# A change to a kernel

A Trainium2 kernel in raw Bass. Each change is traced through the code before it is run; then its result is given, and at the end why.

## The inputs

From the reference program:

~~~python
D_MODEL = 1024
BATCH = 1
SEQ = 512
DEPTH = 1
GRID_W = 64
PLE_DIM = 256
ATT_HEADS = 8
ATT_KV_HEADS = 2
HEAD_DIM = 128
Q_BLOCK = 128
ROPE_THETA = 10000.0
DN_HEADS = 8
DN_DK = 128
DN_DV = 128
CONV_K = 5
CHUNK = 64
EPS = 1e-6
ATT_W = ATT_HEADS * HEAD_DIM
KV_W = ATT_KV_HEADS * HEAD_DIM
DN_KW = DN_HEADS * DN_DK
DN_VW = DN_HEADS * DN_DV
IN_SIZES = (ATT_W, KV_W, KV_W, ATT_W,
            DN_KW, DN_KW, DN_VW, 2 * DN_HEADS, 2 * DN_HEADS, DN_VW,
            D_MODEL, D_MODEL)
IN_W = ATT_W + 2 * KV_W + ATT_W + 2 * DN_KW + DN_VW + 4 * DN_HEADS + DN_VW + 2 * D_MODEL
CTX_LEN = 256
GLA_HEADS = 4
GLA_DK = 64
GLA_DV = 128
GLA_WIDTH = GLA_HEADS * GLA_DV
GATE_RANK = 16
GATE_NORMALIZER = 16.0
POOL_WINDOWS = (2, 4, 8, 16)
POOL_GROUP = 128
POOL_WIDTH = POOL_GROUP * len(POOL_WINDOWS)
MIX_WIDTH = GLA_WIDTH + POOL_WIDTH
Q_COLS = GLA_HEADS * GLA_DK
K_COLS = GLA_HEADS * GLA_DK
V_COLS = GLA_WIDTH
G_COLS = GLA_WIDTH
A_COLS = 2 * GATE_RANK
OFF_K = Q_COLS
def setup_inputs(seed=0):
    out = dict(first_inputs(seed))
    for name, value in second_inputs(seed + 1).items():
        if name != "x":
            out[name + "_2"] = value
    return out
def setup_inputs(seed=0):
    import zlib
    import numpy as np
    out = dict(_drawn_inputs(seed))
    spreads = {}
    factors = {'q_norm': 7.639,
     'k_norm': 8.0,
     'ple_norm': 3.0,
     'norm1_g_2': 3.633,
     'b_decay_2': 3.991,
     'gla_norm_g_2': 23.201,
     'pool_scale_2': 15.747,
     'dn_norm': 5.037,
     'norm_post': 3.817,
     'norm2_g_2': 8.0}
    for name, (base, spread) in spreads.items():
        noise = np.random.default_rng([zlib.crc32(name.encode()), seed]).standard_normal(out[name].shape)
        drawn = base * np.exp(spread * noise) if base else spread * noise
        out[name] = __import__('jax').numpy.asarray(drawn.astype(out[name].dtype))
    for name, factor in factors.items():
        out[name] = (out[name] * factor).astype(out[name].dtype)
    return out
~~~

## The kernel

This version passes the check below. Parts that the changes do not touch are left out, as marked.

~~~python
import itertools
from contextlib import ExitStack
import numpy as np
import concourse.bass as bass
from concourse import mybir
F32 = mybir.dt.float32
U32 = mybir.dt.uint32
ALU = mybir.AluOpType
ACT = mybir.ActivationFunctionType
AXX = mybir.AxisListType.X
P = 128
SEQ, DM = 512, 1024
NT = SEQ // P
KC = DM // P
# ... lines 15 to 24 left out
H2, DK2, DV2 = 4, 64, 128
# ... lines 26 to 37 left out
WC = 256
CK = 64
NCK = SEQ // CK
C_ID, C_ONE, C_EPS = 0, 128, 256
C_SEL = C_EPS + 4
# ... lines 43 to 176 left out
        self.i, self.per, self.at = None, {}, None
# ... lines 178 to 182 left out
    def did(self, ins, sem=None, also=()):
        sem = self.chain if sem is None else sem
        ins.then_inc(sem, 1)
        self.raised[sem] = self.raised.get(sem, 0) + 1
        self.eng.wait_ge(sem, self.value(self.raised, sem))
        for s in also:
            self.raise_(s)
# ... lines 190 to 196 left out
    def need(self, sem, n=1):
        self.followed[sem] = self.followed.get(sem, 0) + n
        self.eng.wait_ge(sem, self.value(self.followed, sem))
# ... lines 200 to 208 left out
        self.at = (dict(self.raised), dict(self.followed))
# ... lines 210 to 212 left out
        for table, before in ((self.raised, self.at[0]), (self.followed, self.at[1])):
# ... lines 214 to 218 left out
def build(nc, a, out, dumps):
    ctx = ExitStack()
    with ctx:
        def sb(name, *shape):
            return ctx.enter_context(nc.sbuf_tensor(name, [P, *shape], F32))
        def sem(name):
            return ctx.enter_context(nc.semaphore(name))
        const = sb("const", C_N)
        ident = const[:, C_ID:C_ID + P]
# ... lines 228 to 238 left out
        fold = const[:, C_SEL:C_SEL + 32]
# ... lines 240 to 246 left out
        ss = small[:, 0:64]
# ... lines 248 to 263 left out
        top = [0]
        def at(off, *shape):
            n = int(np.prod(shape))
            assert off + n <= ARENA, (off, n)
            top[0] = off + n
            v = arena[:, off:off + n]
            if len(shape) == 1:
                return v
            names = "abcde"[:len(shape)]
            return v.rearrange(f"p ({' '.join(names)}) -> p {' '.join(names)}",
                               **{k: s for k, s in zip(names[1:], shape[1:])})
        K = 256
# ... lines 276 to 293 left out
        top[0] = B + 76 * K
# ... lines 295 to 325 left out
        top[0] = D + 16 * K
# ... lines 327 to 367 left out
        ctxt = at(B + 56 * K, NTC, DM)
        rowv = at(B + 80 * K, DM)
        rowv2 = at(top[0], DM)
        tmpB = at(top[0], 2, SEQ)
        junk = at(top[0], DM)
        xn = at(B + 16 * K, NT, DM)
# ... lines 374 to 376 left out
        g2T = at(B + 8 * K, H2, SEQ)
        catT = at(B + 16 * K, KC, SEQ)
# ... lines 379 to 385 left out
        la_at = top[0] = top[0] + DM
        la = at(top[0], NT + NTC, 512)
        G = top[0]
        pm = at(G, 2, NT, SEQ)
        pmT = at(top[0], 2, SEQ)
        top[0] = G + 2048
        kst_at = top[0]
        kst = at(top[0], NT + NTC, 512)
        sq4 = at(top[0], H2, SEQ)
        top[0] -= H2 * SEQ
# ... lines 396 to 403 left out
        scm01, scm23 = at(G, 4, SEQ), at(B + 66 * K, 4, SEQ)
        scm = [scm01[:, n] for n in range(4)] + [scm23[:, n] for n in range(4)]
# ... lines 406 to 410 left out
        zab = at(24 * K, 4, 512)
        rr = zab[:, 0]
        zabs = [zab[:, n] for n in range(4)] + [at(B + 16 * K, 2, 512)[:, n] for n in range(2)]
        x3 = x1
        x3n = at(B, NT, DM)
        h3T = h2T
        rowf = at(B + 16 * K, DM)
        rowg = at(B + 20 * K, DM)
        xg = at(B + 24 * K, 2, DM)
# ... lines 420 to 434 left out
        assert top[0] <= 24 * K
        lshift = at(ARENA - NG - NE, NG + NE)
        xe = at(24 * K, 2, KC, P)
        yb = at(0, 2, DM)
# ... lines 439 to 442 left out
        wout01 = at(top[0], 2, 2, DM)
# ... lines 444 to 446 left out
        ewt = at(top[0], NT, 2)
        slot_f = at(top[0], NT, 2)
        tmax = at(top[0], 16)
        turns_u = at(top[0], 2).bitcast(U32)
        index = at(top[0], ROUNDS * NP + 4).bitcast(U32)
        y_index = at(top[0], ROUNDS * NP).bitcast(U32)
# ... lines 453 to 459 stand in the diff
        win = [win01[:, 0], win01[:, 1], wslot01[:, :, :].rearrange("p a (c n) -> p (a c) n", n=2 * DE),
               at(Y, KC, 2 * DE), at(B, KC, 2 * DE), at(B + 32 * K, KC, 2 * DE)]
        top[0] = Y + KC * 2 * DE
        wout = [wout01[:, 0], wout01[:, 1], at(top[0], 2, DM), at(top[0], 2, DM)]
        assert top[0] <= after_ygat
        top[0] = after_ygat
# ... lines 466 to 468 left out
        wout += [at(top[0], 2, DM), at(16 * K, 2, DM)]
        dummy = const[:, 0:DM]
        wout_early = {(0, 0): gtrow[:, :], (0, 1): const[:, C_HEAD:C_HEAD + DM]}
# ... lines 472 to 484 left out
        def end_banks(t):
            return (psv, psv, pss, pss)[t][:, 2 * (t % 2):2 * (t % 2) + 2, :]
        def scratch(name, *shape):
            return nc.dram_tensor(name, list(shape), F32, kind="Internal").ap()
        xn_dram = scratch("xn_dram", SEQ + 1, DM)
        mix_dram = scratch("mix_dram", P * KC * SEQ)
        y_dram = scratch("y_dram", 2 * SEQ + 1, DM)
        x3_dram = scratch("x3_dram", SEQ, DM)
        gs_dram = scratch("gs_dram", 2, DM)
        psv = ctx.enter_context(nc.psum_tensor("psv", [P, 4, 512], F32))
        pss = ctx.enter_context(nc.psum_tensor("pss", [P, 4, 512], F32))
        names = """chain_v chain_s chain_p phase full_v free_v full_s free_s ld_const ld_vecs ld_rope
# ... lines 497 to 502 left out
            sprev_ready sc_ready o2_ready sq2_ready rt2_ready cat_ready x3_raw x3_ready h3_ready lg_ready
            lexp_ready ld_out half_win win_used wout_used ld_gs yb_ready hidT_ready sil_ready hid_ready out_ready picked_ready icol_ready rows_saved first_ready
# ... lines 505 to 531 left out
        slot_of, before, turn_of, last = [], [], [], {}
# ... lines 533 to 543 left out
        at_key = {key: n for n, (key, _, _, _) in enumerate(weights)}
        def slot_view(n):
            _, _, kc, m = weights[n]
# ... lines 547 to 555 left out
        assert FREED == 4 * HALF
# ... lines 557 to 580 left out
                steps.append(("ada_rows", i))
            if i in (5, 19):
                steps.append(("ada_turn", i))
        S_ATT = 2 + 1 + 8 + 4 + 8
        V_TURN = 9 + NT + 1 + 2
        score_job = {}
        for what, i in steps:
# ... lines 588 to 594 stand in the diff
        SEVEN = [("qkv", 0), ("qkv", 2), ("qkv", 4),
                 ("ga", 0), ("ga", 2), ("bra", 0), ("bra", 2),
                 ("dz", 0), ("dz", 2), ("gd", 0), ("gd", 2), ("brd", 0), ("brd", 2),
                 ("wo", 0), ("wo", 2), ("pleg", 0), ("pleg", 2),
                 ("kv2", 0), ("vp2", 0), ("g2", 0), ("qp2", 0)]
        V_ATT = V_TURN + NH * NT
        SEVEN_JOB = [2, 5, 8, V_ATT, V_ATT + 3, V_ATT + 6, V_ATT + 9, V_ON, V_ON + 3, V_ON + 14, V_ON + 17, V_ON + 20, V_ON + 23,
# ... lines 602 to 628 left out
        def chunk(q, x):
            c = NCK - 1 - q if x else q
            return slice(c * CK, (c + 1) * CK)
        HX = [slice(0, CK), slice(CK, P)]
        def off_block(g, x):
            lower = x == g
            i, j = (32, 0) if lower else (0, 32)
            return slice(x * CK + i, x * CK + i + 32), slice(x * CK + j, x * CK + j + 32), j, i
# ... lines 637 to 642 left out
        def spread(v, n=P):
            return v.unsqueeze(2).broadcast_to([P, v.shape[1], n])
        def over(v, m):
            return v.unsqueeze(1).broadcast_to([P, m, v.shape[1]])
        def by4(v):
            return v.rearrange("p (h n) -> p h n", h=4)
        S_NORM = 219
# ... lines 650 to 657 left out
        def state_at(d, m2, n):
            if n < 4:
                return swork[:, n % 2, d, m2, :]
# ... lines 661 to 663 left out
            return sprev[:, d, m2, 2 * t + u, :]
        def scale_rows(eng, L, V, g):
            for x in range(2):
                o = inv_N[HX[x], g, :, :]
                b = inv_b[HX[x], g, :]
                rows_ = b.unsqueeze(2).broadcast_to([CK, 32, 32]) if x == g else b.unsqueeze(1).broadcast_to([CK, 32, 32])
# ... lines 670 to 674 left out
        def eliminate(L, V, g, j):
            m, w = 31 - j, j + 1
            t = inv_p[g][:, 0:m * w].rearrange("p (i c) -> p i c", c=w)
            L.did(V.tensor_tensor(t, inv_N[:, g, j + 1:32, j:j + 1].broadcast_to([P, m, w]),
                                  inv_X[:, g, j:j + 1, 0:w].broadcast_to([P, m, w]), ALU.mult))
# ... lines 680 to 689 left out
        def _(pe):
            L = Lane(pe, None)
            jobs = {"v": 0, "s": 0}
# ... lines 693 to 695 left out
            def bank(r):
                n = jobs[r]
                if n >= 4:
                    pe.wait_ge(s["free_" + r], n - 3)
                jobs[r] += 1
                return banks[r][:, n % 4, :]
# ... lines 702 to 780 left out
            def turn_chunks(v):
# ... lines 782 to 785 left out
                m.then_inc(s["full_s"], 1)
# ... lines 787 to 790 left out
            def ada_rows():
# ... lines 792 to 797 left out
                m.then_inc(s["full_s"], 1)
                used("s", ("ada", ada[0]), ("ada", ada[0] + 1))
                ada[0] += 2
            def ada_turn():
# ... lines 802 to 806 left out
                m.then_inc(s["full_s"], 1)
# ... lines 808 to 815 left out
            m.then_inc(s["full_s"], 1)
# ... lines 817 to 820 left out
            m.then_inc(s["full_s"], 1)
# ... lines 822 to 835 left out
            strips(bank("s"), w, hT, SEQ).then_inc(s["full_s"], 1)
# ... lines 837 to 866 left out
            for what, i in steps:
                h, t = divmod(i, NT)
                if what == "scores":
                    mm(bank("s"), qkT[:, h, t * P:(t + 1) * P], qkT[:, NH + h // (NH // NKV), :], start=True,
                       stop=True).then_inc(s["full_s"], 1)
# ... lines 872 to 878 left out
                elif what == "head":
                    L.need(s["pT_ready"], NT)
                    kv = 1280 + (i // (NH // NKV)) * HD
                    product(bank("s"), [(atok[:, k, kv:kv + HD], pT[:, i % 2, k, :]) for k in range(NT)])\
                        .then_inc(s["full_s"], 1)
# ... lines 884 to 909 left out
            def off_first(n):
# ... lines 911 to 914 left out
                for h in range(NH):
                    for x in range(2):
                        ib, jb, jc, _ = off_block(g, x)
                        m = mm(o[jb, h * 32:(h + 1) * 32], dC[ib, h, jc:jc + 32], TTb[ib, g, q * 8 + h, :], start=True,
                               stop=True)
                m.then_inc(s["full_s"], 1)
            def off_second(n):
# ... lines 922 to 924 left out
                for h in range(NH):
                    for x in range(2):
                        _, jb, _, _ = off_block(g, x)
                        m = mm(o[jb, h * 32:(h + 1) * 32], T32[jb, g, q * 8 + h, :], dZ[jb, h, :], start=True, stop=True)
                m.then_inc(s["full_s"], 1)
# ... lines 930 to 937 left out
            def new_values(n, hg):
# ... lines 939 to 948 left out
                m.then_inc(s["full_s"], 1)
# ... lines 950 to 968 left out
            for j in range(24 + 2):
# ... lines 970 to 988 left out
                if 0 <= i < 16:
# ... lines 990 to 994 left out
                    m.then_inc(s["full_s"], 1)
# ... lines 996 to 1002 left out
                if j in KK_AT:
                    pe.wait_ge(s["silu_ready"], NH)
                    for q in KK_AT[j]:
# ... lines 1006 to 1010 left out
                        m.then_inc(s["full_s"], 1)
# ... lines 1012 to 1112 left out
            for g in range(4 + 1):
# ... lines 1114 to 1119 left out
                if g >= 1:
                    L.need(s["mT_ready"])
                    o = bank("s")
                    mm(o, wpool[:, g - 1, :], pmT[:, (g - 1) % 2, :], start=True, stop=True)\
                        .then_inc(s["full_s"], 1)
# ... lines 1125 to 1127 left out
            for d in range(2):
                for m2 in range(2):
                    col = d * 256 + m2 * P
# ... lines 1131 to 1133 left out
                    m.then_inc(s["full_s"], 1)
# ... lines 1135 to 1137 left out
                    m.then_inc(s["full_s"], 1)
            for t in range(NT + NTC):
# ... lines 1140 to 1143 left out
                m.then_inc(s["full_s"], 1)
            def gate_row(c0):
                o = bank("s")
                for c in range(4):
                    m = mm(o[:, c * P:(c + 1) * P], mod[:, 16 + c0 + c, 0:1].broadcast_to([P, P]), ident,
                           start=True, stop=True)
                m.then_inc(s["full_s"], 1)
            L.need(s["kst_ready"], NT + NTC)
            L.need(s["k2_ready"])
            for n in range(12):
                if n in (3, 5):
                    gate_row(0 if n == 3 else 4)
                if n == 9:
                    pe.wait_ge(s["ld_wrt"], 32)
                    o = bank("s")
                    product(o[:, 0:NG + NE], [(mod[:, 24 + c, 0:1].broadcast_to([P, P]), wrt[:, c, :])
                                              for c in range(KC)]).then_inc(s["full_s"], 1)
                for d in range(2):
                    t, u = chunk_at(d, n)
                    o = bank("v")
                    tok = slice(u * CH2, (u + 1) * CH2)
                    for m2 in range(2):
                        for hh in range(2):
                            h = 2 * m2 + hh
                            m = mm(o[HX[hh], m2 * P:(m2 + 1) * P], kst[tok, t, d * 256 + h * 64:d * 256 + (h + 1) * 64],
                                   v2[tok, t, h * P:(h + 1) * P], start=True, stop=True)
                    m.then_inc(s["full_v"], 1)
                if n % 2 == 0 and n < 2 * H2:
                    m2, d = divmod(n // 2, 2)
# ... lines 1173 to 1175 left out
                    for t in range(NT):
                        tk = slice(t * P, (t + 1) * P)
                        m = [mm(o[hh][:, tk], kb[HX[hh], d, m2, tk], qb[HX[hh], d, m2, tk], start=True, stop=True)
# ... lines 1179 to 1181 left out
            L.need(s["sc_ready"], 2 * H2)
            L.need(s["sprev_ready"])
            for m2 in range(2):
                o = [bank("s"), bank("s")]
                for d in range(2):
                    for hh in range(2):
                        h = 2 * m2 + hh
                        for t in range(NT):
                            tk = slice(t * P, (t + 1) * P)
                            mm(o[hh][:, tk], v2[:, t, h * P:(h + 1) * P], scm[2 * h + d][:, tk],
                               start=(d == 0 and t == 0), stop=False, skip_group_check=True)
                    for c in range(8):
                        ck = slice(c * CH2, (c + 1) * CH2)
                        m = [mm(o[hh][:, ck], sprev[HX[hh], d, m2, c, :], qb[HX[hh], d, m2, ck], start=False,
                                stop=(d == 1 and c == 7), skip_group_check=True) for hh in range(2)]
                for hh in range(2):
                    m[hh].then_inc(s["full_s"], 1)
            products_by["attention", 0] = jobs["s"]
            wo2 = [slot(("wo2", 0)), slot(("wo2", 1))] + wo23
# ... lines 1201 to 1204 left out
                for c in range(KC):
                    if c == KC // 2:
                        L.need(s["half_ready"])
                    m = mm(o[:, 0:NG + NE], h3T[:, c, t * P:(t + 1) * P], wrt[:, c, :], start=(c == 0),
                           stop=(c == KC - 1))
                m.then_inc(s["full_v"], 1)
# ... lines 1211 to 1242 stand in the diff
                if t == NT - 1:
                    used("v", ("wo2", 0), ("wo2", 1))
                turn_x3(t - 1)
                for b in range(2, 4):
                    token_tile("v", wo2[b], t, catT)
                if t == NT - 1:
# ... lines 1249 to 1268 left out
            for c0 in (0, 4):
                o = bank("s")
                for c in range(4):
                    m = mm(o[:, c * P:(c + 1) * P], mod[:, 40 + c0 + c, 0:1].broadcast_to([P, P]), ident,
                           start=True, stop=True)
                m.then_inc(s["full_s"], 1)
# ... lines 1275 to 1282 left out
            m.then_inc(s["full_s"], 1)
            def turn_xg(o, k, h):
                for c in range(4):
                    m = tr(o[:, c * P:(c + 1) * P], xg[:, k, h * 4 + c::KC], ident)
                m.then_inc(s["full_v"], 1)
            def first_half(o, k, w, freed, second_half_ready, before):
# ... lines 1289 to 1298 left out
                m.then_inc(s["full_s"], 1)
            def turn_hid(o, k, before):
                for c in range(2):
                    m = tr(o[:, c * P:(c + 1) * P], hid[:, k, c::2], ident)
                    if before and c == 0:
                        m.then_inc(s[before], 1)
                m.then_inc(s["full_s"], 1)
            def second_half(banks_, k, n, before):
                for c0, o in zip((0, 512), banks_):
                    for c in range(2):
                        for x in range(2):
                            m = mm(o[x * CAP:(x + 1) * CAP, :], hidT[:, k, c, x * CAP:(x + 1) * CAP],
                                   wout_home(n, x, c)[:, c0:c0 + 512], start=(c == 0), stop=(c == 1))
                            if before and c0 == c == x == 0:
                                m.then_inc(s[before], 1)
                    m.then_inc(s["full_v"], 1)
            assert jobs["s"] % 4 == S_MOE, jobs["s"]
            v0, s0 = jobs["v"], jobs["s"]
            rounds = rounds_of(pe)
            with pe.Fori(0, rounds) as r:
# ... lines 1319 to 1324 left out
                def sbank():
                    n = s0 + round_s[0]
                    round_s[0] += 1
                    pe.wait_ge(s["free_s"], r * (2 * NP) + (n - 3))
                    return pss[:, n % 4, :]
                def turn_pair(n):
                    k = n % 2
                    pe.wait_ge(s[f"xg_k{k}"], r * (HALF * 16) + 16 * (n // 2 + 1))
                    for h in range(2):
                        turn_xg(vbank(), k, h)
                def first(n, before, between=lambda: None):
# ... lines 1336 to 1400 left out
        def _(sp):
            issued = [0]
            def load(dst, src, name):
                sp.dma_start(dst, src).then_inc(s[name], 16)
            def stream_to(key):
                while True:
                    n = issued[0]
                    k, src, _, _ = weights[n]
# ... lines 1409 to 1415 left out
            def load_win(n, x, part=0, parts=1):
                k = n % RING
                c = slice(part * KC // parts, (part + 1) * KC // parts)
                sp.dma_start(win[2 * k + x][:, c, :], win_src[n, x][:, c, :]).then_inc(s["ld_win", k], 16)
            def load_win_halves(n):
                k = n % RING
                for h, signal in ((0, s["half_win"]), (1, s["ld_win", k])):
                    c = slice(h * KC // 2, (h + 1) * KC // 2)
                    for x in range(2):
                        sp.dma_start(win[2 * k + x][:, c, :], win_src[n, x][:, c, :]).then_inc(signal, 16)
            def load_wout(n, x):
                k = n % RING
                sp.dma_start(wout[2 * k + x], wout_src[n, x]).then_inc(s["ld_wout", k], 16)
            def load_wout_early(x, c):
                sp.dma_start(wout_early[x, c], wout_src[RING, x][:, c, :]).then_inc(s["ld_pm", 0], 16)
            def save(t):
                sp.wait_ge(s["x3_ready"], t + 1)
                sp.dma_start(xn_dram[t * P:(t + 1) * P, :], x3n[:, t, :]).then_inc(s["ld_tile", t], 16)
                sp.dma_start(x3_dram[t * P:(t + 1) * P, :], x3[:, t, :]).then_inc(s["ld_tile", t], 16)
            def third_pair(t):
                sp.wait_ge(s["ld_tile", t], 48)
                sp.wait_ge(s["half_ready"], 2 * NT + NTC + t + 1)
                for x in range(2):
                    load_win(2, x, t, NT)
# ... lines 1440 to 1443 left out
            load(const[:, C_HEAD:], a["c_masks"][:, C_HEAD:], "ld_const")
            load(rope, a["c_rope"], "ld_rope")
            load(qkn[:, 0, :], a["q_norm"].partition_broadcast(P), "ld_rope")
            load(qkn[:, 1, :], a["k_norm"].partition_broadcast(P), "ld_rope")
            load(gpar[:, 0, :], a["a_log"].rearrange("a d h -> a (d h)").partition_broadcast(P), "ld_res")
            load(gpar[:, 1, :], a["dt_bias"].rearrange("a d h -> a (d h)").partition_broadcast(P), "ld_res")
            stream_to(("qkv", 3))
            sp.wait_ge(s["zeroed"], 2)
            load(y_dram[0:2 * SEQ, :].rearrange("(p r) (h n) -> p (r h) n", p=P, h=2),
                 arow.rearrange("p a n -> p (a n)").unsqueeze(1).broadcast_to([P, 16, 2 * WC]), "rows_saved")
# ... lines 1454 to 1456 left out
            for t in range(NTC):
                load(ctxt[:, t, :], a["ctx_2"][0, t * P:(t + 1) * P, :], "ld_ctx")
            load(mixT.rearrange("p c n -> p (c n)"), mix_dram.rearrange("(p n) -> p n", p=P), "mix_kept")
            load(rowv, a["norm_post"].partition_broadcast(P), "ld_res")
            load(rowv2, a["ple_norm"].partition_broadcast(P), "ld_res")
            stream_to(("gd", 3))
            load(pinT, a["p_t"], "ld_p")
            stream_to(("brd", 3))
            for t in range(NT):
                load(x1[:, t, :], a["x"][0, t * P:(t + 1) * P, :], "ld_res")
            load(wa2, a["w_a2"].rearrange("p (c n) -> p c n", n=32), "ld_p")
            stream_to(("vp2", 1))
            await_stage(sp, 4)
            load(bdec, a["b_decay_2"].rearrange("a d k -> a (d k)").partition_broadcast(P), "ld_small")
# ... lines 1471 to 1474 left out
            load(wpool, a["w_pool_2"][0].rearrange("g c d -> c g d"), "ld_small")
# ... lines 1476 to 1478 left out
            for q in range(4):
                for d in range(2):
                    load(wdec[32 * q + RANK * d:32 * q + RANK * (d + 1), d * 256:(d + 1) * 256],
# ... lines 1482 to 1486 left out
            stream_to(("wo2", 1))
            sp.wait_ge(s["ld_gs"], 32)
            load(gsp[:, :, :], gs_dram.rearrange("a (p c) -> p a c", p=P), "ld_gs")
            load(wrt[:, :, 0:4], a["w_router_group_2"][0].rearrange("(c p) n -> p c n", p=P), "ld_wrt")
            load(wrt[:, :, 4:36], a["w_router_expert_2"][0].rearrange("(c p) n -> p c n", p=P), "ld_wrt")
            sp.wait_ge(s["kst_ready"], NT + NTC)
            load(wo23[0], wo23_src[0], "ld_small")
            sp.wait_ge(s["sprev_ready"], 1)
            load(wo23[1], wo23_src[1], "ld_small")
            sp.wait_ge(s["full_s"], products_by["attention", 0])
# ... lines 1497 to 1502 stand in the diff
            r, many = products_by["block", len(weights) - 1]
# ... lines 1504 to 1519 stand in the diff
            for x, c in wout_early:
                load_wout_early(x, c)
            load(rowf, a["final_norm_g_2"].rearrange("(a n) -> a n", a=1).partition_broadcast(P), "ld_rowf")
            sp.wait_ge(s["lexp_ready"], 4)
            sp.wait_ge(s["turns_ready"], 2)
            load_wout(2, 1)
            rounds = rounds_of(sp)
            with sp.Fori(0, rounds) as r:
                def next_win(n):
                    for part in range(pieces[n]):
# ... lines 1530 to 1532 left out
                        else:
                            for x in range(2):
                                load_win(n, x, part, pieces[n])
                def next_wout(n, used):
                    sp.wait_ge(s["wout_used"], r * NP + used)
                    for x in range(2):
                        if n != RING or (x, 0) not in wout_early:
                            load_wout(n, x)
# ... lines 1541 to 1549 left out
                with sp.If(r + 1 < rounds):
                    for x, c in wout_early:
                        load_wout_early(x, c)
                    for k in range(RING):
                        used = max(n for n in range(NP) if n % RING == k) + 1
                        sp.wait_ge(s["win_used"], r * FREED + freed_by[used - 1])
                        for part in range(pieces[k]):
                            for x in range(2):
                                load_win(k, x, part, pieces[k])
# ... lines 1559 to 1562 left out
            def x3_again(t):
                sp.dma_start(x3[:, t, :], x3_dram[t * P:(t + 1) * P, :]).then_inc(s["ld_tile", t], 16)
# ... lines 1565 to 1568 left out
            for t in READ:
                if t in READ[2:]:
                    x3_again(t)
                for k in range(2):
                    sp.dma_start(ygat[:, k, t, :], y_dram[k * SEQ + t * P:k * SEQ + (t + 1) * P, :])\
                        .then_inc(s["ld_tile", t], 16)
            for n, t in enumerate(END):
                sp.wait_ge(s["out_ready"], n + 1)
                sp.dma_start(out[0, t * P:(t + 1) * P, :], x3[:, t, :]).then_inc(s["ld_out"], 16)
# ... lines 1578 to 1581 left out
        def _(act):
            L = Lane(act, s["chain_s"])
            seen = [0]
            A = nc.scalar.activation
            def full():
                L.need(s["full_s"])
                seen[0] += 1
                return pss[:, (seen[0] - 1) % 4, :]
            def evict(dst, n, sig, func=ACT.Copy, **kw):
# ... lines 1591 to 1594 left out
                L.did(A(dst, src, func, **kw), s[sig] if sig else None, [s["free_s"]])
# ... lines 1596 to 1599 left out
            def ada_rows():
                b = full()
                if not ada[0]:
                    act.wait_ge(s["rows_saved"], 16)
                L.did(A(arow[:, ada[0] % 2, :], b[:, 0:WC], ACT.Copy), s["row_ready"], [s["free_s"]])
# ... lines 1605 to 1740 left out
            def off_first(n):
                g, _ = step_of(n)
                b = full()
                for x in range(2):
                    _, jb, _, _ = off_block(g, x)
                    L.did(A(dZ[jb, :, :], b[jb, 0:256].rearrange("p (h n) -> p h n", h=NH), ACT.Copy),
                          s["z_ready"] if x else None, [s["free_s"]] if x else [])
            def off_second(n):
                g, _ = step_of(n)
                act.wait_ge(s["tte_ready"], n + 1)
                b = full()
                for x in range(2):
                    _, jb, _, ic = off_block(g, x)
# ... lines 1754 to 1853 left out
            L.did(A(junk, mo[:, 0, :], ACT.Square, accum_out=ss[:, 0:1]), s["sums_ready"])
            root(ss[:, 0:NT])
            for t in range(NT):
                for c0 in (0, 512):
                    evict(et[:, t, c0:c0 + 512], 512, None)
            for t in range(NT):
                b = full()
                L.did(A(x1T[:, 4:8, t * P:(t + 1) * P], by4(b), ACT.Copy), None, [s["half_ready"], s["free_s"]])
# ... lines 1862 to 1872 left out
            def gated_squares(t):
                L.did(A(mo[:, t, :], et[:, t, :], ACT.Square, accum_out=ss[:, t:t + 1]), s["sums_ready"])
# ... lines 1875 to 1883 left out
            for t in range(NT):
                act.wait_ge(s["x1_ready"], NT + t + 1)
                L.did(A(sg[:, NT - 1, :], x1[:, t, :], ACT.Square, accum_out=ss[:, 32 + t:33 + t]))
                if t < 2:
                    context_value(t)
            L.did(A(ss[:, 32:32 + NT], ss[:, 32:32 + NT], ACT.Sqrt, bias=eps, scale=1.0 / DM), s["rs_out"])
# ... lines 1890 to 1895 left out
            corner_of(17, None, ACT.Copy, corner_c)
# ... lines 1897 to 1901 left out
            corner_of(18, None, ACT.Copy, corner_c)
# ... lines 1903 to 1908 left out
            corner_of(20, None, ACT.Copy, corner_c)
            for j in range(2):
                evict(q2T[:, j, :], SEQ, "k2_ready", ACT.Copy, scale=DK2 ** -0.5)
# ... lines 1912 to 1917 left out
            for g in range(4):
                b = full()
                L.did(A(catT[:, 4 + g, :], b, ACT.Copy, scale=cols[:, V_PS + g:V_PS + g + 1]), s["cat_ready"], [s["free_s"]])
            phase(5)
            for n in range(4):
                d, m2 = divmod(n, 2)
# ... lines 1924 to 1929 left out
                L.did(A(dec2[:, d, m2, 0:8], ends, ACT.Exp, scale=1.0 / GATE_NORM), s["bexp_ready"], [s["free_s"]])
                b = full()
                ends = b[:, 0:CTX].rearrange("p (c i) -> p c i", i=CH2)[:, :, CH2 - 1 if d == 0 else 0]
                L.did(A(dec2[:, d, m2, 8:12], ends, ACT.Exp, scale=1.0 / GATE_NORM), s["bexp_ready"], [s["free_s"]])
            for t in range(NT + NTC):
                evict(kst[:, t, :], 512, "kexp_ready", ACT.Exp, scale=1.0 / GATE_NORM)
            L.did(A(ss[:, 60:61], eps, ACT.Sqrt))
            for c0 in (0, 512):
# ... lines 1938 to 1950 stand in the diff
                    turned(h3T, t - 1, gain[:, 16:24], None)
                if t == NT - 1:
                    turned(h3T, t, gain[:, 16:24], None)
                root(ss[:, t:t + 1])
            L.need(s["lg_ready"])
            L.did(A(lexp, lexp, ACT.Exp), s["lexp_ready"])
            for c0 in (0, 512):
                evict(rowg[:, c0:c0 + 512], 512, "lexp_ready")
            b = full()
            L.did(A(row_f[:, NP:], b[:, NP:ROUNDS * NP], ACT.Copy), s["lexp_ready"], [s["free_s"]])
            q0 = seen[0]
            def silu_of(k, job):
                L.need(s["full_s"])
                L.need(s["sil_used"])
                L.did(A(sil[:, k, :], pss[:, (q0 + job) % 4, 0:DE], ACT.Silu), None, [s["sil_ready"]])
            def hid_turned(k, job):
                L.need(s["full_s"])
                L.did(A(hidT[:, k, :, :], pss[:, (q0 + job) % 4, 0:2 * P].rearrange("p (c n) -> p c n", c=2),
                        ACT.Copy), None, [s["hidT_ready"], s["free_s"]])
            raised = {s["sil_ready"]: NP, s["hidT_ready"]: NP, s["free_s"]: NP, s["chain_s"]: 2 * NP, s["mask_kept"]: 1}
            followed = {s["full_s"]: 2 * NP, s["sil_used"]: NP, s["mask_turned"]: 1}
            rounds = rounds_of(act)
            with act.Fori(0, rounds) as r:
# ... lines 1974 to 1982 left out
                L.did(A(mask_t.rearrange("p t n -> p (t n)"), pss[:, q0 % 4, :], ACT.Copy), s["mask_kept"])
# ... lines 1984 to 1988 left out
            def root_of(n):
# ... lines 1990 to 1993 left out
                else:
                    act.wait_ge(s["x3_ready"], NT + n + 1 - sum(u in FOLDED for u in END[:n]))
                    x = x3[:, t, :]
                L.did(A(ygat[:, 0, t, :], x, ACT.Square, accum_out=ss[:, t:t + 1]), s["sq_ready"])
                L.did(A(ss[:, t:t + 1], ss[:, t:t + 1], ACT.Sqrt, bias=eps, scale=1.0 / DM), s["rs_out"])
            root_of(0)
            for t in FOLDED:
                act.wait_ge(s["ld_tile", t], 96)
                for k in range(2):
                    ins = A(ygat[:, k, t, :], ygat[:, k, t, :], ACT.Copy, scale=ewt[:, t, k:k + 1])
# ... lines 2004 to 2007 left out
        def _(pool):
# ... lines 2009 to 2019 left out
            def diagonal(n):
# ... lines 2021 to 2024 left out
                src = TT32[:, g, q * 8:(q + 1) * 8, :].unsqueeze(2).broadcast_to([P, NH, 2, 32])
                m = diag32.rearrange("p (a n) -> p a n", a=2).unsqueeze(1).broadcast_to([P, NH, 2, 32])
# ... lines 2027 to 2086 left out
            pool.wait_ge(s["full_s"], score_job[6 * NT - 1] + 1)
# ... lines 2088 to 2173 left out
            def gather(k, rows_):
                nc.gpsimd.indirect_dma_start(
                    xg[:, k, :], None, xn_dram, bass.IndirectOffsetOnAxis(rows_, 0),
                    bounds_check=SEQ, oob_is_err=False).then_inc(s[f"xg_k{k}"], 16)
# ... lines 2178 to 2190 left out
            pool.wait_ge(s["rows_saved"], 16 * 2)
# ... lines 2192 to 2230 left out
            for k in range(2):
                pool.wait_ge(s[f"xg_k{k}"], last * 16 + 32)
                pool.wait_ge(s[f"st_y{k}"], last * 16 + (32 - 16 * k))
        @block.vector
        def _(dve):
            L = Lane(dve, s["chain_v"])
            seen = [0]
            V = nc.vector
            def full():
                L.need(s["full_v"])
                seen[0] += 1
                return psv[:, (seen[0] - 1) % 4, :]
# ... lines 2243 to 2245 left out
            def squares(v, dst, j):
                L.did(V.tensor_tensor_reduce(j, v, v, 1.0, 0.0, ALU.mult, ALU.add, dst))
# ... lines 2248 to 2251 left out
            def mul(o, x, y, *sig):
                L.did(V.tensor_tensor(o, x, y, ALU.mult), *sig)
# ... lines 2254 to 2360 left out
            for i in range(NH * NT + 1):
                if i < NH * NT:
                    dve.wait_ge(s["full_s"], score_job[i] + 1)
# ... lines 2364 to 2681 left out
            for t in (0, 1):
                gated_embedding(t, 1)
                squares(et[:, t, :], ss[:, t:t + 1], junk)
# ... lines 2685 to 2687 left out
            L.did(V.reciprocal(ss[:, 32:32 + NT], ss[:, 32:32 + NT]))
# ... lines 2689 to 2700 left out
            for c0, n in ((0, SEQ), (SEQ, CTX)):
                b = full()
                L.did(V.tensor_copy(a2T[:, c0:c0 + n], b[:, 0:n]), s["a2_ready"], [s["free_v"]])
# ... lines 2704 to 2715 left out
            for g in range(4):
                b = full()
                if g >= 2:
                    dve.wait_ge(s["cat_ready"], g - 1)
# ... lines 2720 to 2726 left out
            for n in range(4):
                d, m2 = divmod(n, 2)
                L.need(s["bexp_ready"], 2)
                mul(qb[:, d, m2, :], q2T[:, m2, :], eb[:, n % 2, :])
                mul(kb[:, d, m2, :], k2T[:, m2, :], enb[:, n % 2, :], s["qb_ready"])
            for t in range(NT + NTC):
                L.need(s["kexp_ready"])
                kv = kst[:, t, :].rearrange("p (d n) -> p d n", d=2)
                mul(kv, kv, k2[:, t, :].unsqueeze(1).broadcast_to([P, 2, 256]), s["kst_ready"])
            L.did(V.memset(swork[:, 0, :, :, :], 0.0))
            for n in range(12):
                for d in range(2):
# ... lines 2739 to 2743 left out
                    ins = [V.scalar_tensor_tensor(state_at(d, m2, n + 1), state_at(d, m2, n), dec2[:, d, m2, c:c + 1],
                                                  b[:, m2 * P:(m2 + 1) * P], ALU.mult, ALU.add) for m2 in range(2)]
# ... lines 2746 to 2750 left out
                if n % 2 == 0 and n < 2 * H2:
                    m2, d = divmod(n // 2, 2)
                    for hh in range(2):
                        b = full()
                        mul(by4(scm[2 * (2 * m2 + hh) + d]), by4(b), over(blk[d], 4), s["sc_ready"], [s["free_v"]])
            L.raise_(s["sprev_ready"])
            for h in range(H2):
                L.need(s["rt2_ready"])
# ... lines 2759 to 2768 stand in the diff
                turned(h3T, t, gain[:, 16:24], None, "h3_ready")
            def logits(t):
                b = full()
# ... lines 2772 to 2778 stand in the diff
                    if t and b2 == 2:
                        turned_x3(t - 1)
                    cs = slice(b2 * WC, (b2 + 1) * WC)
                    b = full()
                    mul(tmp, b[:, 0:WC], gtrow[:, cs], s["free_v"])
                    add(x1[:, t, cs], x1[:, t, cs], tmp, s["x3_raw"] if b2 == 3 else None)
                if t == NT - 1:
# ... lines 2786 to 2788 left out
                if t < NT - 1:
                    norm(t)
                    scale(x3n[:, t, :], x3[:, t, :], ss[:, t:t + 1], s["x3_ready"])
            turned_x3(NT - 1)
            norm(NT - 1)
            scale(x3n[:, NT - 1, :], x3[:, NT - 1, :], ss[:, NT - 1:NT], s["x3_ready"])
            iota = const[:, C_IOTA:C_IOTA + NE]
            rev = const[:, C_REV:C_REV + EPG]
            L.did(V.tensor_copy(ycol, spare.broadcast_to([P, 2])), s["index_ready"])
            scale(rthr, iota[:, 1:ROUNDS], float(CAP))
            logits(NT - 1)
            def along(v, m):
                return v.unsqueeze(2).broadcast_to([P, v.shape[1], m])
            def first_largest(hot, at_, v, most, tmp):
# ... lines 2803 to 2805 left out
                mul(tmp, tmp, over(rev[:, 0:n], NT))
                L.did(V.tensor_reduce(at_, tmp, AXX, ALU.max))
                L.did(V.tensor_tensor(hot, tmp, along(at_, n), ALU.is_ge))
            gmax, gat, e1, e2, at1, at2, den, _ = [rcol[:, k, :] for k in range(8)]
            ghot = rgrp[:, 1]
            first_largest(ghot, gat, lg[:, :, 0:NG], gmax, rgrp[:, 0])
            ghot_e = ghot.unsqueeze(3).broadcast_to([P, NT, NG, EPG])
            by_group = rexp.rearrange("p t (g e) -> p t g e", g=NG)
            mul(by_group, lg[:, :, 4:36].rearrange("p t (g e) -> p t g e", g=NG), ghot_e)
# ... lines 2815 to 2819 left out
            L.did(V.tensor_tensor(lexp[:, :, NG], e2, e1, ALU.subtract), s["lg_ready"])
            for k in range(2):
                o = pick[:, :, k, :].rearrange("p t (g e) -> p t g e", g=NG)
                mul(o, ghot_e, rhot[:, k].unsqueeze(2).broadcast_to([P, NT, NG, EPG]))
# ... lines 2824 to 2828 left out
            mul(rtok, pick, const[:, C_TOK:C_TOK + 2 * NT].rearrange("p (t k) -> p t k", k=2).unsqueeze(3)
                .broadcast_to([P, NT, 2, NE]))
# ... lines 2831 to 2834 left out
            L.did(V.reciprocal(ewt[:, :, 0], den))
            mul(ewt[:, :, 1], ewt[:, :, 0], e)
            b = full()
            place = b[:, 0:NT * NE].rearrange("p (t n) -> p t n", t=NT).unsqueeze(2).broadcast_to([P, NT, 2, NE])
            mul(rplace, pick, place)
# ... lines 2840 to 2849 left out
            first_round = slice(0, NP)
# ... lines 2851 to 2960 left out
~~~

## The check

Each version is built for the chip and then run in the instruction-level simulator with its race detector on. The run must end, and the outputs must be finite and agree with the reference within bounds. A version can fail by a data race, a semaphore race, a deadlock, NaN or inf, wrong values, a read of memory that it has not written, or a refusal by the build. The simulator fills memory that was never written with NaN and refuses most reads of bytes that still belong to an earlier tile.

## Change 1, to the kernel above

~~~diff
--- before.py
+++ after.py
@@ -453,7 +453,7 @@
         icol = at(top[0], 2).bitcast(U32)
         ycol = at(top[0], 2).bitcast(U32)
         zero = arow[:, 0, 0:P]
-        ygat = at(top[0], 2, NT, DM)
+        ygat = at(131 * K, 2, NT, DM)
         Y = top[0] - 2 * NT * DM
         after_ygat = top[0]
         tok_at = at(0, NT, 2, ROUNDS, NE)
@@ -588,7 +588,7 @@
             if what == "scores":
                 score_job[i] = S_ATT + len(score_job) + sum(w in ("head", "ada_rows", "ada_turn", "gate")
                                                             for w, _ in steps[:steps.index((what, i))])
-        S_MOE = 2
+        S_MOE = 3
         KK_AT = {8: (0, 1), 9: (2, 3)}
         V_CONV = V_TURN + NH * NT + 12
         V_ON = V_CONV + 24 + 3 + (NCK - 1) * 10 + 2
@@ -1211,32 +1211,43 @@
             def turn_x3(t):
                 L.need(s["x3_raw"])
                 turn_features(x3[:, t, :])
+            first = [bank("v") for _ in range(4)]
+            def pooled_part(b):
+                for c in range(4, KC):
+                    mm(first[b][:, 0:WC], catT[:, c, 0:P], wo2[b][:, c, :], start=(c == 4), stop=False)
+            def spread_first():
+                L.need(s["o2_ready"])
+                assert jobs["s"] == S_NORM, jobs["s"]
+                o = bank("s")
+                for h in range(H2):
+                    m = mm(o[:, h * P:(h + 1) * P], ident[:, 32 * h:32 * h + 1].broadcast_to([P, P]), rr[:, 0:P],
+                           start=True, stop=True)
+                m.then_inc(s["full_s"], 1)
+            def spread_others():
+                L.need(s["o2_ready"])
+                for h in range(H2):
+                    hq = slice(h * 32, (h + 1) * 32)
+                    mm(bank("s")[:, 0:SEQ - P], fold[hq, 0:1].broadcast_to([32, P]), rr[hq, P:SEQ], start=True, stop=True)\
+                        .then_inc(s["full_s"], 1)
+            L.need(s["cat_ready"], 4)
+            for b in range(2):
+                pooled_part(b)
             L.need(s["sq2_ready"], H2)
             o = bank("s")
             for h in range(H2):
                 m = mm(o[h * 32:(h + 1) * 32, :], ones[:, 0:32], sq4[:, h, :], start=True, stop=True)
             m.then_inc(s["full_s"], 1)
-            first = [bank("v") for _ in range(4)]
+            pooled_part(2)
+            spread_first()
+            pooled_part(3)
+            L.need(s["cat_ready"])
             for b in range(4):
-                for c in range(4, KC):
-                    mm(first[b][:, 0:WC], catT[:, c, 0:P], wo2[b][:, c, :], start=(c == 4), stop=False)
-                if b == 1:
-                    L.need(s["o2_ready"])
-                    assert jobs["s"] == S_NORM, jobs["s"]
-                    for h in range(H2):
-                        hq = slice(h * 32, (h + 1) * 32)
-                        mm(bank("s"), fold[hq, 0:1].broadcast_to([32, P]), rr[hq, :], start=True, stop=True)\
-                            .then_inc(s["full_s"], 1)
-            L.need(s["cat_ready"], 4)
-            for c in range(2):
-                L.need(s["cat_ready"])
-                for b in range(4):
-                    mm(first[b][:, 0:WC], catT[:, c, 0:P], wo2[b][:, c, :], start=False, stop=False)
-            L.need(s["cat_ready"], 2)
-            for b in range(4):
-                for c in range(2, 4):
+                for c in range(4):
                     m = mm(first[b][:, 0:WC], catT[:, c, 0:P], wo2[b][:, c, :], start=False, stop=(c == 3))
                 m.then_inc(s["full_v"], 1)
+                if b == 1:
+                    spread_others()
+            L.need(s["cat_ready"], H2)
             for t in range(1, NT):
                 for b in range(2):
                     token_tile("v", wo2[b], t, catT)
@@ -1497,6 +1508,9 @@
             for x in range(2):
                 load_win(0, x)
             load_wout(2, 0)
+            sp.wait_ge(s["full_s"], S_NORM)
+            for x in range(2):
+                load_wout(1, x)
             for t in range(NT - 1):
                 save(t)
                 third_pair(t)
@@ -1504,16 +1518,11 @@
             sp.wait_ge(s["full_" + r], many)
             load_win(1, 0)
             await_stage(sp, 6)
+            load_win(1, 1)
             for x in range(2):
                 load_wout(0, x)
+            load(xn_dram[SEQ:, :].rearrange("o (p n) -> (o p) n", p=KC), zero[0:KC, :], "rows_saved")
             save(NT - 1)
-            load(xn_dram[SEQ:, :].rearrange("o (p n) -> (o p) n", p=KC), zero[0:KC, :], "rows_saved")
-            load_win(1, 1)
-            for x in range(2):
-                load_wout(1, x)
-            sp.wait_ge(s["lg_ready"], 1)
-            for k in range(2):
-                sp.wait_ge(s[f"xg_k{k}"], 16)
             third_pair(NT - 1)
             for k in range(2):
                 sp.wait_ge(s[f"st_y{k}"], 16)
@@ -1938,13 +1947,15 @@
                 evict(gtrow[:, c0:c0 + 512], 512, None)
             evict(lshift, NG + NE, None)
             L.need(s["qb_ready"], 4)
-            for h in range(H2):
-                b = full()
-                L.did(A(sq4[:, h, :], b, ACT.Square), s["sq2_ready"])
-                L.did(A(catT[:, h, :], b, ACT.Copy), s["rt2_ready"], [s["free_s"]])
+            for m2 in range(2):
+                both = [(2 * m2 + n, full()) for n in range(2)]
+                for h, b in both:
+                    L.did(A(sq4[:, h, :], b, ACT.Square), s["sq2_ready"])
+                for h, b in both:
+                    L.did(A(catT[:, h, :], b, ACT.Copy), s["rt2_ready"], [s["free_s"]])
             evict(rr, SEQ, "rt2_ready", ACT.Sqrt, bias=eps, scale=1.0 / DV2)
-            L.need(s["full_s"], H2)
-            seen[0] += H2
+            L.need(s["full_s"], H2 + 1)
+            seen[0] += H2 + 1
             act.sem_inc(s["phase"])
             for t in range(NT):
                 if t:
@@ -2759,10 +2770,17 @@
                 o = catT[:, h, :]
                 L.did(V.scalar_tensor_tensor(o, o, cols[:, V_GLA:V_GLA + 1], g2T[:, h, :], ALU.mult, ALU.mult))
             L.need(s["rt2_ready"])
-            L.did(V.reciprocal(rr, rr), s["o2_ready"])
+            def roots_of(c0, c1):
+                L.did(V.reciprocal(rr[:, c0:c1], rr[:, c0:c1]), s["o2_ready"])
+            roots_of(0, P)
+            dve.wait_ge(s["full_s"], S_NORM + 1)
+            o = catT[:, 0:H2, 0:P]
+            mul(o, o, by4(pss[:, S_NORM % 4, :]), s["cat_ready"], [s["free_s"]])
+            roots_of(P, SEQ)
             for h in range(H2):
-                dve.wait_ge(s["full_s"], S_NORM + H2)
-                mul(catT[:, h, :], catT[:, h, :], pss[:, (S_NORM + h) % 4, :], s["cat_ready"], [s["free_s"]])
+                dve.wait_ge(s["full_s"], S_NORM + 1 + h + 1)
+                o = catT[:, h, P:SEQ]
+                mul(o, o, pss[:, (S_NORM + 1 + h) % 4, 0:SEQ - P], s["cat_ready"], [s["free_s"]])
             L.did(V.memset(zero, 0.0))
             tmp = scm01[:, 0, 0:WC]
             def turned_x3(t):
@@ -2772,7 +2790,7 @@
                 L.did(V.scalar_tensor_tensor(lg[:, t, :], b[:, 0:NG + NE], ss[:, t:t + 1], lshift, ALU.mult, ALU.add),
                       s["free_v"])
             def norm(t):
-                squares(x3[:, t, :], ss[:, t:t + 1], scm01[:, 2:4, :].rearrange("p a n -> p (a n)"))
+                squares(x3[:, t, :], ss[:, t:t + 1], zab[:, 2:4].rearrange("p a n -> p (a n)"))
                 inv_root(ss[:, t:t + 1], DM)
             for t in range(NT):
                 for b2 in range(4):
~~~

### Trace

1. The diff in order.
 - `ygat` moves to `131*K`, so `Y`, `win[3]`, `wout[2]` and `wout[3]` move too.
 - `S_MOE` goes from 2 to 3.
 - PE: pooled parts come earlier. The spread of `rr` becomes one bank for columns 0:128 plus four banks for 128:512. The `cat_ready` and `o2_ready` needs change.
 - SP: `load_wout(1, x)` moves to after `full_s >= S_NORM`. `load_win(1, 1)` and the `xn_dram` zero row move up. The `lg_ready` and `xg_k` waits go.
 - ACT: squares and copies run in pairs; it skips `H2 + 1` jobs.
 - DVE: reciprocal in two parts, one wide multiply and four narrow ones, each freeing `free_s`. The `norm` scratch becomes `zab[:, 2:4]`.

2. Space. 131*256 = 33536 and `ygat` has 8192 elements, so it ends at 41728 (163K). `Y` = 33536. `win[3]` takes 4096 elements (131K to 147K, with DE = 256), and `wout[2]` and `wout[3]` take 2048 each, ending at 163K. `assert top[0] <= after_ygat` holds with equality. The position of `G` and `ARENA` is in left-out lines. No printed live buffer is shown colliding.

3. Job count. `products_by["attention", 0]` comes after the four attention banks, and the sum follows. With `S_NORM` = 219, attention is jobs 214 to 217 and the sum is 218 (bank 2). `spread_first` is 219 (bank 3), and `spread_others` is 220 to 223 (banks 0, 1, 2, 3). The total is one more than before, so `S_MOE` = 3 fits. ACT has `seen` = 219 after `rr`, then 224. Its `need(full_s, 5)` agrees.

4. Is the packed spread legal and right? `ident[:, 32*h]` broadcast contracts over 128 partitions and picks row 32h of `rr`. All 128 rows were written by the sum, 32 per head. Every matmul is full height, so no two row tiles meet in bank 3. The K=32 products of `spread_others` go to four separate banks. Each `start=True` clears bits, but nothing accumulates across those slices. DVE reads `by4(pss[:, 3])` as [P,4,128] against `catT[:, 0:4, 0:128]`, with one PSUM input. Values agree.

5. `cat_ready`: ACT gives 4, DVE 1 and then 4, making 9. PE needs 4, 1 and `H2`, making 9. At count 5 PE reads only `catT[:, c, 0:P]`, which the wide multiply finished. Tiles 1 to 3 are read after 9. `o2_ready`: 2 raised and 2 needed. PE reads `rr[:, 0:P]` while DVE inverts `rr[:, P:SEQ]`, and these bytes are disjoint.

6. `L.did` on DVE for `cat_ready` waits for DVE's own count 1, already met by ACT's 4, and then raises `free_s`. Can PE overwrite bank 3 with job 223 while the wide multiply reads it? Before `spread_others`, PE passes `L.need(s["cat_ready"])`, the fifth increment, which is attached to that multiply. Per the Trainium skill on PSUM, an increment attached to an engine instruction fires on its completion. The bank read is closed.

7. The narrow multiplies wait for `full_s` 221 + h and read bank (220+h)%4 = 0, 1, 2, 3. These match the writers. The fifth own `cat_ready` wait is for 5, already reached by the wide multiply, and the next instruction does not depend on these results.

8. Which increments meet the `free_s` waits? `bank("s")` waits for `free_s >= n - 3`: job 219 for 216, 220 for 217, 221 for 218, 222 for 219, 223 for 220. ACT raises 215 to 218 for the four copies. ACT's `evict(rr, ..., "rt2_ready")` should raise 219, and the wide multiply 220.

9. Order of the last two: `did` does `ins.then_inc(sem, 1)`, then the wait, then `for s in also: self.raise_(s)`. So ACT signals `rt2_ready` with the Sqrt and raises `free_s` as a later step. DVE starts on `rt2_ready`: `roots_of(0, P)`, PE's job 219 (which waits only for 216), then the wide multiply and its own `free_s` raise. Nothing on this path waits for ACT's `free_s` raise. Formally the value 219 can come from ACT's raise for job 218 or from DVE's raise for job 219.

10. Does another wait close it? Before job 222, PE waits for `o2_ready` 2 and `cat_ready` 5, both from DVE, and for `free_s` 217 and 218. The 218 is guaranteed by ACT copies before the Sqrt. None implies ACT's fifth raise. Job 222's wait for 219 is therefore reachable through either of two unordered increments. The data in bank 2 is safe anyway, since the Sqrt finished before `rt2_ready`, but the semaphore wait is ambiguous.

11. In the old code DVE waited for `full_s >= S_NORM + H2` before any multiply. That needs job 222, whose wait for 219 only ACT could meet. Thus ACT's raise came before every DVE raise. The removed part of that wait carried this ordering.

12. Deadlock: job 223 needs 220, which is ACT's raise plus DVE's wide multiply, and that multiply waits only for `full_s` 220. The v banks are taken before `sq2_ready`, and DVE frees the earlier v jobs without the sum. No cycle.

13. ACT pairs: both banks of a pair are signalled by PE before the copies free them. `sq2_ready` reaches 4 before the sum, and `rt2_ready` counts are unchanged.

14. SP: `wout` 1 loads after job 218, when the PE reads of `scm` and `sq4` have ended. `tmp` still uses `scm01[:, 0]`, and the norm scratch leaves `scm01[:, 2:4]`. Where `G` lies relative to 147K is not printed. The zero row is read after `save(2)` waited for `x3_ready` 3, which follows `memset(zero)`. Dropping the `lg_ready` and `xg_k` waits leaves `third_pair(3)` with its `ld_tile` and `half_ready` waits. No fault is visible there.

15. Weighing: counts, values and banks agree. The placement of the early loads rests on unprinted offsets. The one fault visible in printed lines is the `free_s` wait of job 222, which ACT's and DVE's unordered raises can both meet. Timing would usually hide it, but a checker that follows ordering should report it. A semaphore race is the forecast, with some doubt about how strictly it is judged.

Verdict before the run: it fails with a semaphore race (chance of passing: 36 in 100).

### Result

The version failed with a semaphore race.

~~~text
SemaphoreRace: DVE (I-12556) increments semaphore 107:free_s from 220 to 221 and is not ordered after PE (I-4900)'s wait for it >= 220, which can be met by Activation (I-8848) (incremented it to 219) and also by this update: on hardware the wait may pass after either.
~~~

## Trying a fix

Steps 9 to 11 found this unordered pair. The message names job 223's wait for 220 rather than job 222's: ACT's raise to 219 and the first narrow multiply's raise to 221 compete. DVE must follow ACT's raise before its first own raise, which covers both waits.

~~~diff
--- before.py
+++ after.py
@@ -2775,4 +2775,5 @@
             roots_of(0, P)
             dve.wait_ge(s["full_s"], S_NORM + 1)
+            dve.wait_ge(s["free_s"], S_NORM)
             o = catT[:, 0:H2, 0:P]
             mul(o, o, by4(pss[:, S_NORM % 4, :]), s["cat_ready"], [s["free_s"]])
~~~

Jobs 0 to 218 give exactly 219 raises, so DVE cannot raise 220 to 224 until ACT's fifth raise has arrived. Each later raise then follows the counts that jobs 222 and 223 await. ACT's raise needs only its Sqrt, so no cycle arises, and no count changes. The remaining risk is a second fault in the moved loads or the dropped SP waits, whose offsets and neighbours are partly unprinted. Chance of passing: 82 in 100.

The patched version passed the check.

The pass bears out the added `dve.wait_ge(s["free_s"], S_NORM)`, a real order between ACT's raise and DVE's; the patched version was not run on a chip. It cures the fault and gives up only the wide multiply's freedom to start before ACT's raise; the same wait on PE before job 219 would also serve. "covers both waits" is loose: job 222's wait already had 218 plus the wide raise. Steps 9 to 11 paired ACT's raise with the wide multiply's raise, not with the first narrow one's that the message names. That jobs 0 to 218 give exactly 219 raises rests on left-out lines; the counts in the message agree with it.

## Why change 1 failed

For a wait for at least a count, an increment that the wait did not count is safe when it is ordered after the wait, or after the increments that the wait counted. DVE's first narrow raise was ordered after neither: with the wide raise it lifts the count by two from 218, so job 223 could go on without ACT's raise.

In the starting kernel `dve.wait_ge(s["full_s"], S_NORM + H2)` kept DVE behind a product that itself waited for ACT's raise.

By the code a chip would keep its data: the Sqrt has read bank 2 before `rt2_ready`, and the wide multiply has read bank 3 before PE passes `cat_ready`. The Trainium skill says that engine-attached increments fire on completion. Only the checker objects; a chip was not run.

The trace in hindsight. The forecast was right. Steps 9 and 11 decided it: the trailing raise and the lost protection.

Step 5 is false in "PE reads `rr[:, 0:P]` while DVE inverts `rr[:, P:SEQ]`": DVE issues that reciprocal after the wide multiply, which waits for `full_s` 220, so job 219 has ended its read by then.

Step 12 is false in "job 223 needs 220, which is ACT's raise plus DVE's wide multiply": 218 plus the wide and first narrow raises is also 220.

Step 15 is false in "The one fault visible in printed lines is the `free_s` wait of job 222": the ambiguous wait is job 223's for 220, the one reported.

Step 10 is false in "Job 222's wait for 219 is therefore reachable through either of two unordered increments". PE's second `L.need(s["o2_ready"])` is met by `roots_of(P, SEQ)`, which DVE issues after its wide `free_s` raise. That raise is therefore ordered before the waits of jobs 220 to 223, and with the 218 earlier raises it already makes 219.

Steps 2 and 14 left buffer placement on unprinted offsets; the patched version's pass reports no fault there.

To carry over. When a change lets a second engine raise a shared counting semaphore earlier, check for every later wait on that count that is not already met by raises ordered before it that each raise which the wait does not count is ordered after the wait, or after the raises that it counts. A first engine's raise that is issued after its data signal is not ordered by that signal.
